# A change to a kernel

A Trainium2 kernel in raw Bass. Each change is traced through the code before it is run; then its result is given, and at the end why.

## The inputs

From the reference program:

~~~python
D_MODEL = 1024
BATCH = 1
SEQ = 256
DEPTH = 2
GRID_W = 64
CTX_LEN = 256
CONV_WIDTH = 3
D_CONV = 512
N_DIFF_HEADS = 4
DIFF_QK_DIM = 64
DIFF_V_DIM = 128
D_ATTN = N_DIFF_HEADS * DIFF_V_DIM
N_FOURIER_GROUPS = 8
FOURIER_GROUP = D_MODEL // N_FOURIER_GROUPS
D_FF = 4 * D_MODEL
Q_BLOCK = 128
ROPE_BASE = 10000.0
LN_EPS = 1e-6
SUBLN_EPS = 1e-5
DEEPNORM_ALPHA = (2.0 * DEPTH) ** 0.25
DEEPNORM_BETA = (8.0 * DEPTH) ** -0.25
N_EVEN = (DEPTH + 1) // 2
N_ODD = DEPTH // 2
COL_CONV = 3 * D_CONV
COL_Q = N_DIFF_HEADS * 2 * DIFF_QK_DIM
COL_K = N_DIFF_HEADS * 2 * DIFF_QK_DIM
COL_V = D_ATTN
Q0 = COL_CONV
K0 = Q0 + COL_Q
V0 = K0 + COL_K
D_IN = V0 + COL_V
N_MIXERS = 2
N_LAYERS_A = (DEPTH + 1) // 2
N_LAYERS_B = DEPTH // 2
FOX_HEADS = 16
FOX_HEAD_DIM = D_MODEL // FOX_HEADS
FOX_IN = 4 * D_MODEL + FOX_HEADS
RET_HEADS = 4
RET_QK_DIM = D_MODEL // RET_HEADS
RET_V_DIM = 2 * D_MODEL // RET_HEADS
RET_CHUNK = 128
N_GROUPS = 4
EXPERTS_PER_GROUP = 8
TOP_K = 2
EPS = 1e-6
def setup_inputs(seed=0):
    out = dict(first_inputs(seed))
    for name, value in second_inputs(seed + 1).items():
        if name != "x":
            out[name + "_2"] = value
    return out
def setup_inputs(seed=0):
    import zlib
    import numpy as np
    out = dict(_drawn_inputs(seed))
    spreads = {}
    factors = {'ada_b': 3.352,
     'lambda_qk': 6.393,
     'subln_g': 8.0,
     'ret_gn_gain_2': 5.215,
     'norm_mix_2': 3.089,
     'router_group_b_2': 5.549,
     'router_expert_b_2': 7.617,
     'norm_final_2': 2.88}
    for name, (base, spread) in spreads.items():
        noise = np.random.default_rng([zlib.crc32(name.encode()), seed]).standard_normal(out[name].shape)
        drawn = base * np.exp(spread * noise) if base else spread * noise
        out[name] = __import__('jax').numpy.asarray(drawn.astype(out[name].dtype))
    for name, factor in factors.items():
        out[name] = (out[name] * factor).astype(out[name].dtype)
    return out
~~~

## The kernel

This version passes the check below. Parts that the changes do not touch are left out, as marked.

~~~python
import math
from contextlib import ExitStack
import numpy as np
import concourse.bass as bass
from concourse import mybir
P = 128
D = 1024
KT = D // P
SEQ = 256
TT = SEQ // P
GRID_W = 64
DEPTH = 2
# ... lines 13 to 35 left out
RING = 4
BANKS = 8
SH1, SC1, G1, SH2, SC2, G2 = (KT * i for i in range(6))
CONSTS = {}
# ... lines 40 to 43 left out
    CONSTS[_name] = (_at, _n)
    _at += _n
N_CONST = _at
# ... lines 47 to 50 left out
VEC2 = {"ln_g": 0, "ln_b": 32, "mix": 64, "ffn": 80, "final": 96, "subln": 104, "conv": 105}
N_VEC2 = 117
ROW_ROUTER = 256
N_ROW = 256 + DEPTH * (GROUPS + E)
NR = GROUPS + E
# ... lines 56 to 78 left out
TILES = {}
_at = 0
for _name, _n in ([("vecs", 2), ("x", 4), ("ada_0", 2), ("z", 4), ("ada_fold_0", 2), ("ada_1", 2),
                   ("ada_fold_1", 2), ("w_in", 8), ("zc", 4), ("w_in_1", 8), ("rope_q", 2),
                   ("w_kv", 8), ("rope_k", 2), ("attn", len(ATTN)), ("mix", 8), ("post1_0", 2), ("mod2_0", 2), ("w1_0", 33), ("w2_0", 8),
                   ("post2_0", 2), ("fold_a", 2), ("mod1_1", 2), ("fold_b", 2), ("dft_in", 8), ("dft_out", 8), ("fourier", 8), ("post1_1", 2), ("fold_c", 1),
                   ("mod2_1", 2), ("w1_1", 33), ("w2_1", 8), ("post2_1", 2),
                   ("fox_norm", 1), ("forget", 1), ("fox_q", 8), ("fox_k", 8), ("fox_v", 4), ("fox_attn", len(FOX)), ("fox_out", 8),
# ... lines 87 to 93 stand in the diff
    f32, f32r, i32, u32 = mybir.dt.float32, mybir.dt.float32r, mybir.dt.int32, mybir.dt.uint32
    ALU, ACT, AX = mybir.AluOpType, mybir.ActivationFunctionType, mybir.AxisListType
    ds = bass.ds
    with ExitStack() as ctx:
        start_of = {}
        def sb(name, shape, dt=f32):
            start_of[name] = -(-nc.sbuf_base // 32) * 32
            return ctx.enter_context(nc.sbuf_tensor(name, shape, dt))[tuple(slice(None) for _ in shape)]
        sems = {}
        def S(name):
            if name not in sems:
                sems[name] = ctx.enter_context(nc.semaphore(name))
            return sems[name]
        dense_w = sb("dense_w", [P, RING, 2, D])
# ... lines 108 to 111 left out
        const = sb("const", [P, N_CONST])
        vec = sb("vec", [P, P + N_VEC2])
        mod = sb("mod", [P, DEPTH, 6 * KT, 2])
# ... lines 115 to 118 left out
        router_w = sb("router_w", [P, DEPTH, KT, NR])
        forget_w = sb("forget_w", [P, KT, FOX_HEADS])
        forget_b = sb("forget_b", [FOX_HEADS, 1])
        small = sb("small", [P, 136])
# ... lines 123 to 127 left out
        def part(t, at, *shape):
            n = int(np.prod(shape))
            v = t[:, at:at + n]
            if len(shape) == 2:
                return v.rearrange("p (a b) -> p a b", a=shape[0])
            if len(shape) == 3:
                return v.rearrange("p (a b c) -> p a b c", a=shape[0], b=shape[1])
            return v
        pieces = ew.rearrange("p (j a r n) -> p j a r n", j=PIECES // 2, a=2, r=2)
        wk = work[:, :]
# ... lines 138 to 175 left out
        w_low = parts("w_low", "dense_w", 0, [RING, 2, D])
# ... lines 177 to 195 left out
        fexp = [part(wk, 6144, 2, 384), part(wk, 9728, 2, 384)]
        fpT = part(wk, 6912, 2, 384)
# ... lines 198 to 203 stand in the diff
        xg_more = part(wk, 3072, KT, P)
        sil = part(wk, 4096, 512)
        hid = part(wk, 4608, 512)
        hidT = part(wk, 5120, 4, P)
        y_high = parts("y_high", "work", 5632, [D])
        y_low = parts("y_low", "work", 9728, [D])
# ... lines 210 to 213 left out
        pickT = parts("pickT", "work", 7680, [TT * P])
        slot_w = small[:, 92:93]
# ... lines 216 to 218 left out
        out_tok = part(wk, 8704, TT, D)
# ... lines 220 to 245 left out
        ffn_gain = sb("ffn_gain", [P, DEPTH * KT])
# ... lines 247 to 251 left out
        tile_ready = S("tile_ready")
# ... lines 253 to 256 left out
        rows_used = S("rows_used")
        def vcol(at):
            return vec[:, at:at + 1]
# ... lines 260 to 266 stand in the diff
                sc, sh = (SC1, SH1) if name[3] == "1" else (SC2, SH2)
                return lambda k: mcol(l, sc + k), lambda k: mcol(l, sh + k)
            at = 16 * l + 8 * (name[4] == "2")
            return lambda k: vcol(P + VEC2["ln_g"] + at + k), lambda k: vcol(P + VEC2["ln_b"] + at + k)
        def out_of(name, n):
            return S("normed"), KT * ALL_NORMS.index(name) + n
        PAIRED = ["mod2_0", "mod2_1", "fox_norm", "ret_norm"]
        def paired(part, name, n):
            return S(f"pair_{part}"), KT * PAIRED.index(name) + n
        def bank(t):
            return ps[t % BANKS]
        def wait_tile(eng, t):
            eng.wait_ge(tile_ready, t + 1)
        def wait_evac(eng, t):
            eng.wait_ge(evacuated[t % BANKS], t // BANKS + 1)
        def open_bank(pe, t, i=0):
            if t >= BANKS:
                pe.wait_ge(evacuated[t % BANKS], t // BANKS + i)
        def evac(ins, t):
            return ins.then_inc(evacuated[t % BANKS], 1)
        WEIGHTS = [("ada", [A["ada_w"][0][:, r * D:(r + 1) * D] for r in range(ADA_PE)], ["ada_0", "ada_1"])]
        WEIGHTS += [("w_in", [A["w_in"][0][:, i * D:(i + 1) * D] for i in range(3)], ["w_in", "w_in_1", "w_kv"]),
                    ("mix", [A["w_out_mix"][0]], ["mix"])]
        for l in range(DEPTH):
            WEIGHTS += [(f"w1_{l}", [A["mlp_w1"][l][:, i * D:(i + 1) * D] for i in range(4)], [(f"w1_{l}", 8 * i + i // 2) for i in range(4)]),
                        (f"w2_{l}", [A["mlp_w2"][l][i * D:(i + 1) * D, :] for i in range(4)], [None, None, None, f"w2_{l}"])]
# ... lines 293 to 316 left out
        for at, (name, i, j) in enumerate(CHUNKS):
# ... lines 318 to 332 left out
        def wait_used(sp, at):
            if LAST_TILE[at] is None:
                sp.wait_ge(rows_used, USED[at])
            else:
                wait_tile(sp, LAST_TILE[at])
        def wait_chunk(eng, at):
            eng.wait_ge(dense_in[at % RING], 16 * (at // RING + 1))
        def split_high(act, at, scale=1.0):
# ... lines 341 to 343 left out
            nc.scalar.activation(HIGH_OF[at], dense_w[:, at % RING], ACT.Copy, scale=scale).then_inc(S("w_high_ready"), 1)
        def split_low(dve, at, scale=None):
            dve.wait_ge(S("w_high_ready"), SPLIT_NO[at])
            high = HIGH_OF[at].bitcast(f32)
            if scale is None:
                ins = nc.vector.tensor_tensor(w_low[:, at % RING], dense_w[:, at % RING], high, ALU.subtract)
            else:
                ins = nc.vector.scalar_tensor_tensor(w_low[:, at % RING], dense_w[:, at % RING], scale, high, ALU.mult, ALU.subtract)
# ... lines 352 to 354 left out
        def load_ada(queue, q):
# ... lines 356 to 358 left out
            queue.dma_start(ada_w[q % HALVES], A["ada_w"][r // 6][k * P:(k + 1) * P, (r % 6) * D:(r % 6 + 1) * D]).then_inc(
# ... lines 360 to 364 left out
        def _(sp):
            def load(at):
                if at >= RING:
                    wait_used(sp, at - RING)
                sp.dma_start(dense_w[:, at % RING], SOURCE[at].rearrange("(k p) n -> p k n", p=P)).then_inc(dense_in[at % RING], 16)
            def load_experts(l, pair, j, swap=None):
                for a in range(2):
                    e = ds(2 * pair + a if swap is None else 2 * pair + swap if a == 0 else 2 * pair + 1 - swap, 1)
                    if j < KT // 2:
                        src = A["expert_w_gu_2"][l, e, j * 2 * P:(j + 1) * 2 * P, :]
                    else:
                        src = A["expert_w_down_2"][l, e, (j - KT // 2) * 2 * P:(j - KT // 2 + 1) * 2 * P, :]
                    sp.dma_start(pieces[:, j, a].rearrange("p r n -> p (r n)"), src.rearrange("e (p r) n -> p (e r n)", r=2)).then_inc(
                        expert_in[2 * j + a], 16)
            sp.dma_start(const[:, 0:N_FIRST], A["consts"][:, 0:N_FIRST]).then_inc(S("in_const"), 16)
            sp.dma_start(x_tok, A["x"][0].rearrange("(t p) d -> p t d", p=P)).then_inc(S("in_x"), 16)
            for at in range(chunk("w_in", 1, 0)):
                load(at)
            sp.dma_start(ctx_tok, A["ctx"][0].rearrange("(t p) d -> p t d", p=P)).then_inc(S("in_ctx"), 16)
            sp.dma_start(const[:, N_FIRST:], A["consts"][:, N_FIRST:]).then_inc(S("in_const_rest"), 16)
# ... lines 385 to 388 left out
            wait_tile(sp, TILES["fold_a"] + 1)
            sp.dma_start(dft, A["dft"]).then_inc(S("in_dft"), 16)
            for at in range(chunk("w1_1", 0, 0), chunk("ret_in", 0, 0)):
                load(at)
            wait_tile(sp, TILES["fox_attn"] + fox_tile(KT - 1, 5))
            for j in range(3):
                load_experts(0, 0, j)
            for l in range(DEPTH):
                wait_tile(sp, TILES["ret_out" if l else "fox_out"] + 7)
                for j in range(3 if l == 0 else 4, PIECES // 2):
                    load_experts(l, 0, j)
# ... lines 400 to 405 stand in the diff
                    for j in range(PIECES // 2):
                        sp.wait_ge(expert_used, PIECES * (PAIRS * l + i - 1) + 2 * j + 2)
                        load_experts(l, i, j, swap)
                if l == 0:
                    for q in range(4):
                        wait_evac(sp, TILES["combine_0"] + q)
                    sp.dma_start(decay, A["decay"].rearrange("p (a b) -> p a b", a=RET_HEADS)).then_inc(S("in_decay"), 16)
# ... lines 413 to 416 left out
                    wait_tile(sp, TILES["ret_g1"] + 7)
# ... lines 418 to 420 left out
            for t in range(TT):
                sp.wait_ge(S("out_act"), t + 1)
                sp.wait_ge(S("out_dve"), t + 1)
                sp.dma_start(out[0, t * P:(t + 1) * P, :], out_tok[:, t]).then_inc(S("out_stored"), 16)
            sp.wait_ge(S("out_stored"), 16 * TT)
        @block.tensor
        def _(pe):
            mm = nc.tensor.matmul
            ident = K("ident")
            def by_rows(name, i, tile, tiles, piece, ready=None, opens=True, closes=True):
                for j in range(RING):
# ... lines 432 to 435 left out
                    for n in range(tiles):
# ... lines 437 to 441 left out
                        if closes and j == RING - 1:
                            last.then_inc(tile_ready, 1)
# ... lines 444 to 467 left out
            def stat(t, weights, src, tiles, ready):
# ... lines 469 to 472 left out
                last.then_inc(tile_ready, 1)
            def squares_ready(name):
                def ready(k):
                    if k % 2 == 0:
                        pe.wait_ge(S("squares"), 4 * ALL_NORMS.index(name) + k // 2 + 1)
# ... lines 478 to 487 left out
            def rms_norm(name):
                stat(TILES[name], K("mean_d"), squares, KT, squares_ready(name))
                keep_warm(TILES[name] + 1, WARM)
# ... lines 491 to 494 left out
            nc.tensor.transpose(bank(t)[:, P:P + N_VEC2], vrow2[0:N_VEC2, :], ident[0:N_VEC2, 0:N_VEC2]).then_inc(tile_ready, 1)
            mm(bank(t + 1)[:, 0:N_ROW], K("ones")[0:1, :], rows_in[0:1, :], start=True, stop=True).then_inc(tile_ready, 1)
            def turn(name, src):
                for q in range(4):
# ... lines 499 to 504 left out
                    last.then_inc(tile_ready, 1)
            def fold_ada(t, *rotations):
                for x, r in enumerate(rotations):
# ... lines 508 to 511 left out
                    last.then_inc(tile_ready, 1)
            pe.wait_ge(S("in_x"), 16)
            turn("x", x_tok)
            def ada(r, then=None):
                for c in range(RING):
                    at = chunk("ada", r, c)
                    wait_chunk(pe, at)
                    for q in range(2):
# ... lines 520 to 526 left out
                        if c == RING - 1:
                            last.then_inc(tile_ready, 1)
# ... lines 529 to 532 left out
                for q in range(2):
# ... lines 534 to 539 left out
                    last.then_inc(tile_ready, 1)
# ... lines 541 to 563 left out
            def swapped(name, raw):
                for b in range(2):
# ... lines 566 to 569 left out
                    last.then_inc(tile_ready, 1)
# ... lines 571 to 582 left out
            for step in range(N_DIFF + 2):
                if step < N_DIFF:
                    pe.wait_ge(S("rope_q_out"), step // 2 + 1)
                    pe.wait_ge(S("rope_k_out"), step // 2 + 1)
                    for qt in range(TT):
                        for c in range(2):
                            t = T0 + diff_tile(step, 2 * qt + c)
                            open_bank(pe, t)
                            mm(bank(t)[:, :], qrot[c][:, step, qt * P:(qt + 1) * P], kall[:, step, :],
                               start=True, stop=True).then_inc(tile_ready, 1)
                if 1 <= step <= N_DIFF:
                    g = step - 1
                    for qt in range(TT):
# ... lines 596 to 600 left out
                        last.then_inc(tile_ready, 1)
# ... lines 602 to 608 left out
                    last.then_inc(tile_ready, 1)
                if step >= 2:
# ... lines 611 to 614 left out
                    mm(bank(t)[:, 0:SEQ], K("mean_v"), sq_o[g % 2], start=True, stop=True).then_inc(tile_ready, 1)
# ... lines 616 to 621 left out
            def mlp(l):
                layer_norm(f"post1_{l}", resid, lambda k: wait_evac(pe, TILES["mix" if l == 0 else "fourier"] + k),
                           fold_last if l else None)
                layer_norm(f"mod2_{l}", h, lambda k: pe.wait_ge(*out_of(f"post1_{l}", k + 1)))
# ... lines 626 to 636 left out
            layer_norm("mod1_1", h, lambda k: pe.wait_ge(*out_of("post2_0", k + 1)), lambda: fold_ada(TILES["fold_b"], 8, 9))
            pe.wait_ge(S("in_dft"), 16)
            for g in range(KT):
                t = TILES["dft_in"] + g
                pe.wait_ge(*out_of("mod1_1", g + 1))
# ... lines 642 to 645 left out
                last.then_inc(tile_ready, 1)
            for g in range(KT):
# ... lines 648 to 655 left out
                last.then_inc(tile_ready, 1)
# ... lines 657 to 666 left out
            for k in range(KT):
                pe.wait_ge(*out_of("fox_norm", k + 1))
                last = mm(bank(t)[0:FOX_HEADS, 0:SEQ], forget_w[:, k, :], u[:, k, :], start=k == 0, stop=k == KT - 1)
            last.then_inc(tile_ready, 1)
# ... lines 671 to 681 left out
            def gate_tile(n):
# ... lines 683 to 690 left out
                last.then_inc(tile_ready, 1)
            for step in range(FOX_HEADS // 2 + 1):
                if step < FOX_HEADS // 2:
                    for a in range(2):
# ... lines 695 to 700 left out
                        last.then_inc(tile_ready, 1)
                for n in FOX_GATES_AT.get(step, ()):
                    gate_tile(n)
                if step >= 1:
                    g = step - 1
                    for a in range(2):
# ... lines 707 to 711 left out
                        last.then_inc(tile_ready, 1)
# ... lines 713 to 723 left out
                    last.then_inc(tile_ready, 1)
            by_rows("fox_out", 0, TILES["fox_out"], 8, columns(fgate_high, fgate_low), lambda j: pe.wait_ge(S("fgate_low"), 2 * j + 2))
            def experts(l):
                out = TILES["ret_out" if l else "fox_out"]
                for q in range(4):
                    t = TILES[f"hn_{l}"] + q
                    tt, half = q % 2, q // 2
                    open_bank(pe, t)
                    for n in range(4):
# ... lines 733 to 735 left out
                        last = nc.tensor.transpose(apart, h[:, k, tt * P:(tt + 1) * P], ident)
                    last.then_inc(tile_ready, 1)
                t = TILES[f"router_{l}"]
                open_bank(pe, t)
# ... lines 740 to 742 left out
                        last = mm(bank(t)[:, tt * NR:(tt + 1) * NR], h[:, k, tt * P:(tt + 1) * P], router_w[:, l, k, :],
                                  start=k == 0 and tt == 0, stop=k == KT - 1 and tt == TT - 1)
# ... lines 745 to 753 stand in the diff
                open_bank(pe, t)
                pe.wait_ge(S("choices"), l + 1)
# ... lines 756 to 759 left out
                mm(bank(t)[:, 2 * E:3 * E], K("ones"), pick_e[:, 2, 1, :], start=False, stop=True).then_inc(tile_ready, 1)
# ... lines 761 to 773 left out
                def gather(half, source):
                    for k in range(4 * half, 4 * half + 4):
                        for tt in range(TT):
                            for x in (hn_high, hn_low):
                                last = mm(free[2 + half][:, (k % 4) * P:(k % 4 + 1) * P], x[:, tt, k * P:(k + 1) * P], source[:, tt, :],
                                          start=tt == 0 and x is hn_high, stop=tt == TT - 1 and x is hn_low)
# ... lines 780 to 782 left out
                def project(rows, loaded, used=None, first=SLOTS):
                    for k in range(KT):
# ... lines 785 to 789 left out
                        if used is not None:
                            last.then_inc(used, 1)
                    return last
                def down(loaded, used=None, first=SLOTS):
                    for f in range(4):
# ... lines 795 to 799 left out
                        if used is not None:
                            last.then_inc(used, 1)
                    return last
                def turn_pick(source, done):
                    for tt in range(TT):
                        last = nc.tensor.transpose(free[1][:, tt * P:(tt + 1) * P], source[:, tt, :], ident)
                    last.then_inc(done, 1)
                def turn_hidden(done):
# ... lines 808 to 814 stand in the diff
                                      start=False, stop=False)
                    return last
                def pending(count):
# ... lines 818 to 824 left out
                with pe.Fori(0, PAIRS) as i:
# ... lines 826 to 867 left out
                    pe.wait_ge(S("xg_act"), count + 1)
                    pe.wait_ge(S("xg_dve"), count + 1)
                    for first in (SLOTS, LARGE):
# ... lines 871 to 876 stand in the diff
            experts(0)
            rms_norm("ret_norm")
            for i, name in enumerate(("ret_q", "ret_k", "ret_v0", "ret_v1")):
                by_rows("ret_in", i, TILES[name], 4 if i in (2, 3) else 8, (tokens if i in (2, 3) else columns)(*second),
                        None if i else pairs_of("ret_norm"))
            pe.wait_ge(S("rotated"), 2)
            for hd in range(RET_HEADS):
                t = TILES["ret_scores"] + hd
                open_bank(pe, t)
# ... lines 886 to 889 left out
                last.then_inc(tile_ready, 1)
            for n in range(8):
                wait_evac(pe, TILES["ret_v0"] + n)
            for n in range(8):
                t = TILES["ret_pv"] + n
                hd = n // 2
                open_bank(pe, t)
# ... lines 897 to 902 left out
                last.then_inc(tile_ready, 1)
# ... lines 904 to 910 left out
                by_rows("ret_in", i, TILES[name], 8, columns(*second))
            for g in range(2):
                eight = slice(KT * g, KT * (g + 1))
# ... lines 914 to 928 stand in the diff
            def copy_out(t, dst, src, func=None, scale=1.0):
                wait_tile(act, t)
                return evac(fn(dst, src, func or ACT.Copy, scale=scale), t)
            def square(name, src, wait_piece):
                for p in range(4):
                    wait_piece(p)
                    fn(squares[:, 2 * p:2 * p + 2, :], src[:, 2 * p:2 * p + 2, :], ACT.Square).then_inc(S("squares"), 1)
            def deviation(dst, t, eps=0):
                wait_tile(act, t)
                at = CONSTS["eps"][0] + eps
                evac(fn(dst, bank(t)[:, 0:SEQ], ACT.Sqrt, bias=const[:, at:at + 1]), t)
            def ln_squares(name):
                square(name, centered, lambda p: act.wait_ge(S("centered"), 4 * NORMS.index(name) + p + 1))
# ... lines 942 to 945 left out
            def token_deviation(n, src):
                act.wait_ge(S("token_mean"), n + 1)
                for tt in range(TT):
                    last = fn(proj[:, 4 * tt:4 * tt + 4, :].rearrange("p k n -> p (k n)"), src[:, tt, :], ACT.Square,
                              bias=small[:, 66 + 8 * n + tt:67 + 8 * n + tt], accum_out=small[:, 68 + 8 * n + tt:69 + 8 * n + tt])
                last.then_inc(S("token_squares"), 1)
                act.wait_ge(S("token_squares"), n + 1)
                at = CONSTS["eps"][0]
                fn(small[:, 70 + 8 * n:72 + 8 * n], small[:, 68 + 8 * n:70 + 8 * n], ACT.Sqrt, scale=1.0 / D,
                   bias=const[:, at:at + 1]).then_inc(S("token_deviation"), 1)
            def ln_out(name, dst, done):
                scale, shift = norm_affine(name)
                for k in range(KT):
                    act.wait_ge(S("standardized"), KT * NORMS.index(name) + k + 1)
                    fn(dst[:, k, :], centered[:, k, :], ACT.Identity, scale=scale(k), bias=shift(k)).then_inc(S(done or "normed"), 1)
# ... lines 961 to 963 left out
            def rms_squares(name, wait_piece):
                square(name, h, wait_piece)
                deviation(rms_rstd, TILES[name])
            def added(name):
                return lambda p: [wait_evac(act, TILES[name] + n) for n in (2 * p, 2 * p + 1)]
            def high_of_u(name, where):
                for k in range(KT):
                    act.wait_ge(*out_of(name, k + 1))
                    fn(pairs[where][:, k, HIGH, :], u[:, k, :], ACT.Copy).then_inc(S("pair_high"), 1)
# ... lines 973 to 981 left out
            act.dma_start(vrow1, A["vec1"]).then_inc(S("in_small"), 16)
            act.dma_start(vrow2[0:N_VEC2, :], A["vec2"]).then_inc(S("in_small"), 16)
            act.dma_start(rows_in[:, :], A["rows"]).then_inc(S("in_small"), 16)
# ... lines 985 to 995 left out
            for k in range(KT):
                act.wait_ge(S("x_made"), k + 1)
                fn(uu_high[:, k, 0, :], uu[:, k, 0, :], ACT.Copy).then_inc(S("uu_high"), 1)
# ... lines 999 to 1010 left out
            for k in range(KT):
                wait_evac(act, TILES["zc"] + k // 2)
                fn(uu[:, k, 1, :], uu[:, k, 1, :], ACT.Identity, scale=mcol(0, SC1 + k, 1), bias=mcol(0, SH1 + k, 1)).then_inc(
                    S("uc_made"), 1)
            for k in range(KT):
                act.wait_ge(S("uc_made"), k + 1)
                fn(uu_high[:, k, 1, :], uu[:, k, 1, :], ACT.Copy).then_inc(S("uu_high"), 1)
# ... lines 1018 to 1032 left out
            for n in range(4):
                fn(cat_high[:, n, :], cat[:, n, :], ACT.Copy).then_inc(S("cat_high"), 1)
            def high_of_head(g):
                act.wait_ge(S("sub_out"), g + 1)
                fn(cat_high[:, 4 + g, :], cat[:, 4 + g, :], ACT.Copy).then_inc(S("cat_high"), 1)
            act.wait_ge(S("lam_sums"), 2)
            fn(small[:, 4:6], small[:, 0:2], ACT.Exp).then_inc(S("lam_exps"), 1)
            T0 = TILES["attn"]
            for step in range(N_DIFF + 2):
                if step < N_DIFF:
                    for n in range(4):
# ... lines 1044 to 1048 left out
                        evac(fn(expd[:, qt, c, :], bank(t)[:, :], ACT.Exp, bias=small[:, 16 + n:17 + n],
                                accum_out=small[:, 24 + n:25 + n]), t)
                if 1 <= step <= N_DIFF:
# ... lines 1052 to 1060 left out
                    fn(sq_o[g % 2], bank(t)[:, 0:SEQ], ACT.Square).then_inc(S("sub_squares"), 1)
# ... lines 1062 to 1076 left out
            def mlp(l):
# ... lines 1078 to 1083 left out
                def squared(i, p):
# ... lines 1085 to 1087 left out
                    fn(hidden[:, n:n + 2, LOW, :], hidden[:, n:n + 2, HIGH, :], ACT.Square).then_inc(S("hidden_square"), 1)
                    act.wait_ge(S("hidden_square"), 16 * l + 4 * i + p + 1)
                    fn(pairs["hidden"][:, n:n + 2, HIGH, :], hidden[:, n:n + 2, LOW, :], ACT.Copy).then_inc(S("hidden_high"), 1)
# ... lines 1091 to 1115 left out
            for g in range(KT):
                t = TILES["dft_out"] + g
                wait_tile(act, t)
                fn(spectrum_high[:, g, :], bank(t)[:, 0:SEQ], ACT.Copy).then_inc(S("spectrum_high"), 1)
# ... lines 1120 to 1124 left out
            rms_squares("fox_norm", lambda p: act.wait_ge(*out_of("post2_1", 2 * p + 2)))
# ... lines 1126 to 1130 left out
            fn(flog[:, 1, :], flog[:, 0, :], ACT.Exp, scale=-1.0).then_inc(S("forget_exp"), 1)
# ... lines 1132 to 1148 left out
            def high_of_gated(g):
                wait_evac(act, T1 + fox_tile(g, 4))
                fn(fgate_high[:, g, :], fgate[:, g, :], ACT.Copy).then_inc(S("fgate_high"), 1)
            T1 = TILES["fox_attn"]
            for step in range(FOX_HEADS // 2 + 1):
                if step < FOX_HEADS // 2:
                    for a in range(2):
# ... lines 1156 to 1160 left out
                        for qt, (c0, nk) in enumerate(((0, P), (P, SEQ))):
                            last = fn(fexp[step % 2][:, a, c0:c0 + nk], bank(t)[:, c0:c0 + nk], ACT.Exp,
                                      bias=small[:, at + qt:at + qt + 1], accum_out=small[:, at + 4 + qt:at + 5 + qt])
# ... lines 1164 to 1184 left out
            def experts(l):
                eps = const[:, CONSTS["eps"][0]:CONSTS["eps"][0] + 1]
                fn(small[:, 90:91], eps, ACT.Sqrt)
                for q in range(4):
                    wait_tile(act, TILES[f"hn_{l}"] + q)
                    at = 80 + 2 * (q // 2) + q % 2
                    fn(part(wk, 4096 + 512 * q, 512), bank(TILES[f"hn_{l}"] + q)[:, :], ACT.Square,
                       accum_out=small[:, at:at + 1]).then_inc(S("hn_moments"), 1)
                act.wait_ge(S("hn_stats"), 2 * l + 1)
                fn(small[:, 86:88], small[:, 84:86], ACT.Sqrt, scale=1.0 / D, bias=eps).then_inc(S("hn_moments"), 1)
                act.wait_ge(S("hn_stats"), 2 * l + 2)
                for q in range(4):
                    fn(hn_part(hn_high, q), bank(TILES[f"hn_{l}"] + q)[:, :], ACT.Copy, scale=small[:, 88 + q % 2:89 + q % 2]).then_inc(S("hn_high"), 1)
                for half in range(2):
                    fn(y_high[:, half * 512:(half + 1) * 512], const[:, 0:512], ACT.Copy, scale=0.0).then_inc(S("y_act"), 1)
                act.wait_ge(S("in_late"), 16 * 5)
                act.wait_ge(S("group_max"), l + 1)
                for tt in range(TT):
                    fn(rt[:, 0 + 4 * tt:4 + 4 * tt], lg[:, tt, 0:GROUPS], ACT.Exp, bias=rt[:, 8 + tt:9 + tt],
                       accum_out=rt[:, 10 + tt:11 + tt]).then_inc(S("group_exp"), 1)
# ... lines 1205 to 1213 left out
                def take_hidT(done):
                    fn(hidT, free[0][:, :].rearrange("p (f n) -> p f n", f=4), ACT.Copy).then_inc(done, 1)
                def take_y(done):
                    for half in range(2):
                        fn(y_high[:, half * 512:(half + 1) * 512], free[2 + half][:, :], ACT.Copy, scale=slot_w).then_inc(done, 1)
# ... lines 1219 to 1221 left out
                with act.Fori(0, PAIRS) as i:
# ... lines 1223 to 1242 left out
                    act.wait_ge(S("hidden_turned"), n + 1)
                    take_hidT(S("hidT_ready"))
# ... lines 1245 to 1250 stand in the diff
                    evac(fn(h[:, 2 * q:2 * q + 2, :], bank(t)[:, :].rearrange("p (k n) -> p k n", k=2), ACT.Copy), t)
            experts(0)
            split("ret_in", 0, 0)
            rms_squares("ret_norm", lambda p: wait_evac(act, TILES["combine_0"] + p))
            split("ret_in", 0, 1)
            high_of_u("ret_norm", "second")
# ... lines 1257 to 1273 left out
            for hd in range(RET_HEADS):
                wait_evac(act, TILES["gn_mean"] + hd)
                fn(rqk[:, 4 * hd:4 * hd + 4, :], ro[:, 4 * hd:4 * hd + 4, :], ACT.Square).then_inc(S("gn_squares"), 1)
# ... lines 1277 to 1282 left out
            def high_of_heads(g):
                for hd in (2 * g, 2 * g + 1):
                    act.wait_ge(S("ret_normed"), hd + 1)
                    for n in range(4 * hd, 4 * hd + 4):
                        fn(rgate_high[:, n, :], rgate[:, n, :], ACT.Copy).then_inc(S("rgate_high"), 1)
# ... lines 1288 to 1296 left out
            high_of_heads(1)
            split("ret_out", 0, 2)
            split("ret_out", 0, 3)
# ... lines 1300 to 1310 stand in the diff
            chain = S("dve_chain")
            n_chain = [0]
            def link(ins):
# ... lines 1314 to 1316 left out
            def over_tiles(v, n):
                return v.unsqueeze(1).broadcast_to([P, n, SEQ])
            def inv_std(dst, t):
                wait_evac(dve, t)
                link(V.reciprocal(dst, dst))
            def low_of_u(name, where):
                for k in range(KT):
                    dve.wait_ge(*out_of(name, k + 1))
# ... lines 1325 to 1330 left out
            def split_ahead(name, i, j, blocks, after=None):
# ... lines 1332 to 1334 left out
                elif after is not None:
# ... lines 1336 to 1339 left out
            def standardize(name, src, idle=None):
                t = TILES[name]
                wait_tile(dve, t)
                if NORMS.index(name):
                    dve.wait_ge(S("standardized"), KT * NORMS.index(name))
# ... lines 1345 to 1348 left out
                dve.wait_ge(S("centered"), 4 * NORMS.index(name) + 4)
# ... lines 1350 to 1386 left out
            def rms_norm(name, gain):
                inv_std(rms_rstd, TILES[name])
                for k in range(KT):
                    V.scalar_tensor_tensor(u[:, k, :], h[:, k, :], gain(k), rms_rstd, ALU.mult, ALU.mult).then_inc(S("normed"), 1)
# ... lines 1391 to 1398 left out
            for n in range(2):
                V.tensor_tensor_reduce(out=small[:, 64:128], in0=rowbc[:, 128 * n:128 * n + 64],
                                       in1=rowbc[:, 128 * n + 64:128 * n + 128], scale=1.0, scalar=0.0,
                                       op0=ALU.mult, op1=ALU.add, accum_out=small[:, n:n + 1]).then_inc(S("lam_sums"), 1)
                dve.wait_ge(S("lam_sums"), n + 1)
            def token_stats(n, src):
                at = 64 + 8 * n
                link(V.tensor_reduce(small[:, at:at + 2], src, AX.X, ALU.add))
                V.tensor_scalar(small[:, at + 2:at + 4], small[:, at:at + 2], -1.0 / D, None, ALU.mult).then_inc(S("token_mean"), 1)
# ... lines 1408 to 1449 left out
            def roped(name, b, raw, scale, at):
# ... lines 1451 to 1453 left out
                V.scalar_tensor_tensor(rope_b, raw, scale, cos, ALU.mult, ALU.mult).then_inc(S("rope_cos_part"), 1)
# ... lines 1455 to 1690 left out
            def experts(l):
# ... lines 1692 to 1698 left out
                dve.wait_ge(S("hn_moments"), 5 * l + 4)
                V.tensor_tensor(small[:, 84:86], small[:, 80:82], small[:, 82:84], ALU.add).then_inc(S("hn_stats"), 1)
                V.tensor_scalar(y_low, const[:, 0:D], 0.0, None, ALU.mult).then_inc(S("y_dve"), 1)
                V.tensor_scalar(pickT, const[:, 0:SEQ], 0.0, None, ALU.mult).then_inc(S("pick_wT_ready"), 1)
                dve.wait_ge(S("hn_moments"), 5 * l + 5)
                V.reciprocal(small[:, 88:90], small[:, 86:88]).then_inc(S("hn_stats"), 1)
                dve.wait_ge(S("hn_stats"), 2 * l + 2)
# ... lines 1706 to 1712 left out
                bias = rowbc[:, ROW_ROUTER + NR * l:ROW_ROUTER + NR * (l + 1)]
# ... lines 1714 to 1824 left out
                def take_pick_wT(done):
                    V.tensor_reduce(slot_w, free[1][:, 0:SEQ], AX.X, ALU.add)
                    V.tensor_scalar(pickT, free[1][:, 0:SEQ], 0.0, None, ALU.is_gt).then_inc(done, 1)
                def take_y(made, at, done):
                    for half in range(2):
                        dve.wait_ge(made, at + half + 1)
                        eight = slice(half * 512, (half + 1) * 512)
# ... lines 1832 to 1844 left out
                with dve.Fori(0, PAIRS) as i:
# ... lines 1846 to 1883 left out
                    take_xg(xg, S("xg_dve"))
                    dve.wait_ge(S("pick_turned"), n + 1)
                    weigh(pick_w, linked, S("pick_w_ready"))
# ... lines 1887 to 1892 stand in the diff
                    evac(V.tensor_copy(h[:, 2 * q:2 * q + 2, :], bank(t)[:, :].rearrange("p (k n) -> p k n", k=2)), t)
                for q in range(4):
                    wait_evac(dve, TILES[f"combine_{l}"] + q)
            experts(0)
            split("ret_in", 0, 0)
            rms_norm("ret_norm", lambda k: vcol(P + VEC2["mix"] + 8 + k))
            split("ret_in", 0, 1)
            low_of_u("ret_norm", "second")
# ... lines 1901 to 1922 left out
            dve.wait_ge(S("in_decay"), 16)
# ... lines 1924 to 1941 left out
            def gate_heads(g):
                for hd in (2 * g, 2 * g + 1):
                    four = slice(4 * hd, 4 * hd + 4)
# ... lines 1945 to 1963 left out
            split("ret_out", 0, 3)
            for j in range(RING):
# ... lines 1966 to 1976 stand in the diff
            for q in range(16):
                load_ada(pool, q)
            wait_tile(pool, TILES["w_in_1"] + 7)
            for c in range(2):
                other = slice((1 - c) * DIFF_QK, (2 - c) * DIFF_QK)
# ... lines 1982 to 1984 left out
            for l in range(DEPTH):
                pool.dma_start(router_w[:, l], A["router_w"][l].rearrange("(k p) n -> p k n", p=P)).then_inc(S("in_late"), 16)
            pool.dma_start(forget_w[:, :, :], A["fox_w_in_2"][0, :, 4 * D:4 * D + FOX_HEADS].rearrange(
                "(k p) n -> p k n", p=P)).then_inc(S("in_late"), 16)
            pool.dma_start(forget_b[:, :], A["fox_b_f_2"].rearrange("a n -> n a")).then_inc(S("in_late"), 16)
            for l in range(DEPTH):
                name = f"mod2_{l}"
                scale, shift = norm_affine(name)
                for k in range(KT):
                    pool.wait_ge(S("standardized"), KT * NORMS.index(name) + k + 1)
                    nc.gpsimd.tensor_scalar(u[:, k, :], centered[:, k, :], scale(k), shift(k), ALU.mult, ALU.add).then_inc(
# ... lines 1996 to 1999 left out
            pool.dma_start(ffn_gain[:, :].rearrange("p (k r) -> p k r", r=2),
                           A["vec2"][VEC2["ffn"]:VEC2["ffn"] + DEPTH * KT, :].rearrange("n q -> (n q)").rearrange(
# ... lines 2002 to 2022 left out
        at, n = CONSTS[name]
# ... lines 2024 to 2081 left out
def declare(nc, arrays):
    A = {k: nc.dram_tensor(f"in_{k}", v.shape, mybir.dt.from_np(v.dtype), kind="ExternalInput").ap()
         for k, v in arrays.items()}
    return A, nc.dram_tensor("out_0", (1, SEQ, D), mybir.dt.float32, kind="ExternalOutput").ap()
def kernel(**inputs):
# ... lines 2087 to 2090 left out
    A, out = declare(nc, arrays)
# ... lines 2092 to 2094 left out
~~~

## The check

Each version is built for the chip and then run in the instruction-level simulator with its race detector on. The run must end, and the outputs must be finite and agree with the reference within bounds. A version can fail by a data race, a semaphore race, a deadlock, NaN or inf, wrong values, a read of memory that it has not written, or a refusal by the build. The simulator fills memory that was never written with NaN and refuses most reads of bytes that still belong to an earlier tile.

## Change 1, to the kernel above

~~~diff
--- before.py
+++ after.py
@@ -87,7 +87,7 @@
                    ("hn_0", 4), ("router_0", 2), ("combine_0", 4),
                    ("ret_norm", 1), ("ret_q", 8), ("ret_k", 8), ("ret_v0", 4), ("ret_v1", 4), ("ret_scores", 4), ("ret_pv", 8), ("gn_mean", 4), ("gn_var", 4), ("ret_g0", 8), ("ret_g1", 8),
                    ("ret_out", 8), ("hn_1", 4), ("router_1", 2), ("combine_1", 4),
-                   ("final_norm", 1), ("final", 4)]):
+                   ]):
     TILES[_name] = _at
     _at += _n
 def build(nc, A, out):
@@ -198,6 +198,7 @@
         cum = part(wk, 8192, SEQ)[0:FOX_HEADS, :]
         ncum = part(wk, 8448, SEQ)[0:FOX_HEADS, :]
         flog = part(wk, 8704, 4, SEQ)[0:FOX_HEADS]
+        gain_row = dense_w[:, 0, 0, :]
         hn_high = parts("hn_high", "work", 0, [TT, D])
         hn_low = parts("hn_low", "u", 0, [TT, D])
         xg = part(wk, 2048, KT, P)
@@ -260,7 +261,7 @@
         def mcol(l, at, c=0):
             return mod[:, l, at, c:c + 1]
         NORMS = ["post1_0", "mod2_0", "post2_0", "mod1_1", "post1_1", "mod2_1", "post2_1"]
-        ALL_NORMS = NORMS + ["fox_norm", "ret_norm", "final_norm"]
+        ALL_NORMS = NORMS + ["fox_norm", "ret_norm"]
         def norm_affine(name):
             l = int(name[-1])
             if name.startswith("mod"):
@@ -400,6 +401,9 @@
                 if l == 0:
                     for j in range(RING):
                         load(chunk("ret_in", 0, j))
+                if l == DEPTH - 1:
+                    sp.dma_start(gain_row, A["vec2"][VEC2["final"]:VEC2["final"] + KT, :].rearrange("q n -> (q n)").unsqueeze(0).broadcast_to(
+                        [P, D])).then_inc(S("in_decay"), 16)
                 sp.wait_ge(S(f"more_known_{l}"), 1)
                 with sp.Fori(1, PAIRS) as i:
                     swap = sp.value_load(more_i[0:1, ds(i + 3 * PAIRS, 1)], min_val=0, max_val=1)
@@ -745,9 +749,14 @@
                 last.then_inc(tile_ready, 1)
                 A0 = TILES[f"combine_{l}"]
                 total, free = [bank(A0 + q) for q in range(4)], [bank(A0 + 4 + q) for q in range(4)]
+                by_tokens = l == DEPTH - 1
                 def take_h(q):
                     open_bank(pe, A0 + q)
-                    mm(total[q][:, :], ident, h[:, 2 * q:2 * q + 2, :].rearrange("p k n -> p (k n)"), start=True, stop=False)
+                    if by_tokens:
+                        for n in range(4):
+                            mm(total[q][:, n * P:(n + 1) * P], h[:, q % 2 * 4 + n, q // 2 * P:(q // 2 + 1) * P], ident, start=n == 0, stop=False)
+                    else:
+                        mm(total[q][:, :], ident, h[:, 2 * q:2 * q + 2, :].rearrange("p k n -> p (k n)"), start=True, stop=False)
                 take_h(0)
                 take_h(1)
                 t = TILES[f"router_{l}"] + 1
@@ -808,7 +817,16 @@
                     for f in range(4):
                         last = nc.tensor.transpose(free[0][:, f * P:(f + 1) * P], every_other(hid, f), ident)
                     last.then_inc(done, 1)
+                def add_tokens(q, stop=False):
+                    for y in (y_high, y_low):
+                        last = mm(total[q][:, :], pickT[:, q // 2 * P:(q // 2 + 1) * P], y[:, q % 2 * 512:(q % 2 + 1) * 512],
+                                  start=False, stop=stop and y is y_low)
+                    return last
                 def add_up():
+                    if by_tokens:
+                        for q in range(4):
+                            last = add_tokens(q)
+                        return last
                     for k in range(KT):
                         for y in (y_high, y_low):
                             last = mm(total[k // 2][:, (k % 2) * SEQ:(k % 2 + 1) * SEQ], y[:, k * P:(k + 1) * P], pickT,
@@ -871,6 +889,10 @@
                         with pe.If(first_rows == first):
                             down(loaded, expert_used, first)
                 pending((PAIRS + 1) * (l + 1))
+                if by_tokens:
+                    for q in range(4):
+                        add_tokens(q, True).then_inc(tile_ready, 1)
+                    return
                 add_up()
                 for q in range(4):
                     mm(total[q][:, 0:2], ident, zrow[:, 0:2], start=False, stop=True).then_inc(tile_ready, 1)
@@ -914,15 +936,6 @@
                 by_rows("ret_out", g, TILES["ret_out"], 8, columns(rgate_high[:, eight], rgate_low[:, eight]),
                         lambda j: pe.wait_ge(S("rgate_low"), KT * g + 2 * j + 2), g == 0, g == 1)
             experts(1)
-            rms_norm("final_norm")
-            pe.wait_ge(*out_of("final_norm", KT))
-            for q in range(4):
-                t = TILES["final"] + q
-                open_bank(pe, t)
-                for n in range(4):
-                    k = (q % 2) * 4 + n
-                    last = nc.tensor.transpose(bank(t)[:, n * P:(n + 1) * P], u[:, k, (q // 2) * P:(q // 2 + 1) * P], ident)
-                last.then_inc(tile_ready, 1)
         @block.scalar
         def _(act):
             fn = nc.scalar.activation
@@ -1245,6 +1258,9 @@
                     act.wait_ge(expert_used, PIECES * n + PIECES)
                     act.wait_ge(S("pick_wT_ready"), (PAIRS + 1) * l + i + 2)
                     take_y(S("y_act"))
+                if l == DEPTH - 1:
+                    fn(small[:, 90:91], eps, ACT.Sqrt)
+                    return
                 for q in (0, 2):
                     t = TILES[f"combine_{l}"] + q
                     wait_tile(act, t)
@@ -1300,11 +1316,18 @@
             for j in range(RING):
                 split("ret_out", 1, j)
             experts(1)
-            rms_squares("final_norm", lambda p: wait_evac(act, TILES["combine_1"] + p))
+            for q in range(4):
+                t = TILES["combine_1"] + q
+                wait_tile(act, t)
+                at = 80 + 2 * (q % 2) + q // 2
+                fn(part(wk, 512 * q, 512), bank(t)[:, :], ACT.Square, accum_out=small[:, at:at + 1]).then_inc(S("hn_moments"), 1)
+            act.wait_ge(S("hn_stats"), 5)
+            at = CONSTS["eps"][0]
+            fn(small[:, 86:88], small[:, 84:86], ACT.Sqrt, scale=1.0 / D, bias=const[:, at:at + 1]).then_inc(S("hn_moments"), 1)
+            act.wait_ge(S("hn_stats"), 6)
             for q in (0, 2):
-                t = TILES["final"] + q
-                wait_tile(act, t)
-                fn(out_tok[:, q // 2, 0:512], bank(t)[:, :], ACT.Copy).then_inc(S("out_act"), 1)
+                wait_evac(act, TILES["combine_1"] + q)
+                fn(out_tok[:, q // 2, 0:512], out_tok[:, q // 2, 0:512], ACT.Copy, scale=small[:, 88 + q // 2:89 + q // 2]).then_inc(S("out_act"), 1)
         @block.vector
         def _(dve):
             V = nc.vector
@@ -1887,6 +1910,8 @@
                     dve.wait_ge(S("added"), n + 1)
                     take_pick_wT(S("pick_wT_ready"))
                     take_y(S("y_act"), 2 * ((PAIRS + 1) * l + i + 1), S("y_dve"))
+                if l == DEPTH - 1:
+                    return
                 for q in (1, 3):
                     t = TILES[f"combine_{l}"] + q
                     wait_tile(dve, t)
@@ -1966,11 +1991,21 @@
                 split("ret_out", 1, j)
             add_to_h("ret_out")
             experts(1)
-            rms_norm("final_norm", lambda k: vcol(P + VEC2["final"] + k))
+            dve.wait_ge(S("in_decay"), 32)
+            for q in range(4):
+                t = TILES["combine_1"] + q
+                eight = slice(q % 2 * 512, (q % 2 + 1) * 512)
+                wait_tile(dve, t)
+                evac(V.tensor_tensor(out_tok[:, q // 2, eight], bank(t)[:, :], gain_row[:, eight], ALU.mult), t)
+            dve.wait_ge(S("hn_moments"), 14)
+            V.tensor_tensor(small[:, 84:86], small[:, 80:82], small[:, 82:84], ALU.add).then_inc(S("hn_stats"), 1)
+            dve.wait_ge(S("hn_moments"), 15)
+            V.reciprocal(small[:, 88:90], small[:, 86:88]).then_inc(S("hn_stats"), 1)
+            dve.wait_ge(S("hn_stats"), 6)
             for q in (1, 3):
-                t = TILES["final"] + q
-                wait_tile(dve, t)
-                V.tensor_copy(out_tok[:, q // 2, 512:1024], bank(t)[:, :]).then_inc(S("out_dve"), 1)
+                wait_evac(dve, TILES["combine_1"] + q)
+                V.tensor_scalar(out_tok[:, q // 2, 512:1024], out_tok[:, q // 2, 512:1024], small[:, 88 + q // 2:89 + q // 2], None,
+                                ALU.mult).then_inc(S("out_dve"), 1)
         @block.gpsimd
         def _(pool):
             pool.wait_ge(S("mod_ready"), 1)
~~~

### Trace

1. The hunks in order.
 - `TILES` loses `final_norm` and `final`.
 - `gain_row` becomes a name for `dense_w[:, 0, 0, :]`.
 - `ALL_NORMS` loses its last name.
 - SP loads `gain_row` in layer 1, counted on `in_decay`.
 - PE `take_h` gets a token-major form for layer 1.
 - `add_tokens` and `add_up` get the matching form.
 - PE ends layer 1 with four `add_tokens(q, True)` and no `zrow` matmul.
 - The PE final norm and transposes go.
 - ScalarE `experts(1)` returns early after a dummy Sqrt into `small[:, 90:91]`.
 - ScalarE then squares the four `combine_1` banks into work 0..2047, takes the root, and scales `out_tok` in place.
 - VectorE `experts(1)` returns early; it multiplies the banks by the gain into `out_tok`, sums, takes the reciprocal, and scales.

2. Tables. The removed names stand last in `TILES` and last in `ALL_NORMS`, so every earlier tile number and every `KT * ALL_NORMS.index(name)` count keeps its value. The waits on `squares`, `normed` and the `final` tiles leave together with their increments in all three engine blocks.

3. Load of `gain_row`. Source rows 96..103 of `vec2`, flattened "q n -> (q n)", give 1024 values with d = 128*k + p. The old gain was `vcol(P + 96 + k)`, column k of the transposed `vec2`, which has the same order. The destination is [128, 1024] and the source repeats, which the Trainium skill permits for a DMA.

 Can slot 0 still be in use? `w_low` lies over `dense_w` at 0, so the `ret_out` matmuls read it. SP has already passed `wait_tile(sp, TILES["ret_out" if l else "fox_out"] + 7)`, and those matmuls finish in order. Both splits precede the matmuls. In layer 0 the same ring takes `ret_in` while the experts run, so the `dense_w` ring is not the experts' own storage. This closes.

4. `in_decay`. The decay DMA adds 16, the gain DMA 16 more. Could the gain fill VectorE's `wait_ge(S("in_decay"), 16)`? It is issued only after `ret_out + 7`, whose operand `rgate` depends on VectorE work after that wait. The final wait of 32 needs both full counts. Closed.

5. `take_h` in layer 1. For q = 0 it multiplies `h[:, 0..3, 0:128]` as stationary by `ident`, giving [token, feature] in columns 0..511. For q = 1, k is 4..7 with tokens 0..127; for q = 3, k is 4..7 with tokens 128..255. `start=n == 0` clears the bits of the whole bank. Columns 128..511 then find clear bits and are overwritten, as the Trainium skill's page on PSUM describes for a later matmul without the flag. Only one group owns each `total` bank, so no second clearing falls in the middle.

6. `add_tokens`. Stationary `pickT[:, q//2*128 ...]` is [slot, token]; moving `y[:, q%2*512 ...]` is [slot, 512]. The output is [128, 512], exactly one bank. The old form computed the transpose of the same product from the same two operands. `add_up` still returns the last matmul. In the last round `stop` is true only on `y_low`, whose increment raises `tile_ready`: four increments for four `combine_1` tiles, as before.

7. Statistics. Each expert layer adds 5 to `hn_moments` and 2 to `hn_stats`, so the tail begins at 10 and 4. Four squares bring 14; VectorE waits 14, adds, and raises `hn_stats` to 5. ScalarE waits 5 and its root brings 15. VectorE waits 15 and its reciprocal brings 6. Both engines wait 6. There is no cycle.

 Columns: q = 0, 1, 2, 3 write 80, 82, 81, 83. The sum of 80:82 and 82:84 pairs 80 with 82 (tokens 0..127) and 81 with 83 (tokens 128..255). The squares read the bank before the gain, as an RMS norm needs. The scale is 1/D, and `88 + q // 2` picks the token tile.

8. Work overlaps. The squares go to 512*q, work 0..2047, which is `hn_high`. Its PE readers are the gathers, all before `combine_1`'s last matmuls, and ScalarE waits for the tile. Closed.

 `out_tok` is 8704..10751 and `y_low` is 9728..10751, so `out_tok[:, 1]` lies on `y_low`. Can VectorE overwrite `y_low` while PE still reads it? q = 0 and 1 write 8704..9727, outside it. q = 2 writes 9728..10239 after tile 2, while PE at q = 3 reads `y[:, 512:1024]`, 10240..10751. q = 3 writes that half after tile 3. `y_high` (5632..6655) and `pickT` (7680..7935) are outside. The overlap is safe by halves.

9. `out_tok` handoff. VectorE writes all four parts and evacuates each. ScalarE scales q = 0 and 2 after `wait_evac`; VectorE scales q = 1 and 3 after its own. SP needs one count from each engine per token tile: `out_act` and `out_dve` reach 1 after q = 0 and 1, then 2 after q = 2 and 3. Every half is stored after scaling.

10. Early returns. The skipped copies back to `h` and the skipped VectorE waits on `combine_1` evacuation served only the removed norm. Each bank still gets exactly one evacuation, now always from VectorE, so `wait_evac` sees the count it expects. `small[:, 90:91]` is only a dummy destination.

11. Shared bank. For each q, ScalarE runs `fn(part(wk, 512 * q, 512), bank(t)[:, :], ACT.Square, ...)` and VectorE runs `V.tensor_tensor(out_tok[...], bank(t)[:, :], ...)`. Both wait only for the tile. Nothing orders the two reads, and both can begin at once on bank `combine_1 + q`. Does this fail? By bytes, both accesses only read; the sole writer is PE, ordered by `tile_ready`, and no later tile writes the bank. The Trainium skill states that on silicon a ScalarE read with a VectorE read in one bank and quadrant does raise a collision. The check is the simulator's race detector. Nothing printed shows whether it counts two reads of a bank as a conflict, so this stays open as the one real risk.

12. Operands. VectorE takes one PSUM and one SBUF input, both [128, 512], and writes SBUF. ScalarE reads PSUM and writes SBUF. No GpSimd or DMA operand lies in PSUM. `gain_row` needs no new space.

13. Weighing. Layout, counts, flags and overlaps all agree, and no deadlock or unwritten read appears. The riskiest new access in terms of data is `out_tok[:, 1]` over `y_low`, closed by `wait_tile(dve, t)` together with the half that each q reads. The unordered pair of bank reads in step 11 is the only candidate for a failure; as two reads, it changes no value in a model that orders writes. The forecast is a pass, with a bank conflict as the alternative.

Verdict before the run: it passes the check (chance of passing: 64 in 100).

### Result

The version failed with a data race.

~~~text
PsumBankConflict: PSUM bank conflict (core 0): Activation READ(bank5) and the earlier DVE READ(bank5) both use PSUM bank 5, partitions 0-31, and nothing orders them: the earlier instruction is DVE instruction #1508 and engine Activation is only synchronized with DVE instructions through #1507.
Prior Instruction I-13671 : DVE TensorTensor wait:S[tile_ready]>=382 out=[dt.float32@work_set+8704:[[11776, 128], [1, 512]]] in=[dt.float32@bank5_set:[[512, 128], [1, 512]], dt.float32@dense_w_set:[[8192, 128], [1, 512]]] op=AluOpType.mult  update:S[evacuated_5]++1
Current Instruction I-11397 : ACT Activation wait:S[tile_ready]>=382 out=[dt.float32@work_set:[[11776, 128], [1, 512]], dt.float32@small_set+80:[[136, 128], [1, 1]]] in=[dt.float32@bank5_set:[[512, 128], [1, 512]], 0, 1, 0] func=ActivationFunctionType.Square  update:S[hn_moments]++1
~~~

## Why change 1 failed

Another version passed the same check. Against the failing version:

~~~diff
--- before.py
+++ after.py
@@ -1996,6 +1996,7 @@
                 t = TILES["combine_1"] + q
                 eight = slice(q % 2 * 512, (q % 2 + 1) * 512)
                 wait_tile(dve, t)
+                dve.wait_ge(S("hn_moments"), 10 + q + 1)
                 evac(V.tensor_tensor(out_tok[:, q // 2, eight], bank(t)[:, :], gain_row[:, eight], ALU.mult), t)
             dve.wait_ge(S("hn_moments"), 14)
             V.tensor_tensor(small[:, 84:86], small[:, 80:82], small[:, 82:84], ALU.add).then_inc(S("hn_stats"), 1)
~~~

After the last expert round both engines read each `combine_1` bank. ScalarE runs `fn(part(wk, 512 * q, 512), bank(t)[:, :], ACT.Square, ...)` and VectorE runs `evac(V.tensor_tensor(out_tok[:, q // 2, eight], bank(t)[:, :], gain_row[:, eight], ALU.mult), t)`. Each is held only by `wait_tile` on the same tile. The message shows both with `S[tile_ready]>=382` on bank 5, and says that Activation is synchronized with DVE only through #1507, while the read is #1508. The deciding rule is in the message and on the skill's PSUM page: two engines in one bank and quadrant need an order, reads included.

The repair adds `dve.wait_ge(S("hn_moments"), 10 + q + 1)`. Layer 0's five increments and layer 1's first five make 10, and square q brings 11 + q, so the VectorE read of bank q starts only after ScalarE's read of it has completed. No cycle arises: the four squares wait on tiles alone, and `hn_stats` is awaited after them. This cures the fault.

A chip could be harmed too. The PSUM page reports ScalarE-read with VectorE-read raising `PSUM_COLLISION` on 20/20 executes when their streams overlapped, with colliding readers mostly getting wrong data. This kernel on a chip: not run.

The trace in hindsight. Step 11 found the exact pair, cited the rule and left the pair open. Its remarks that "both accesses only read" and that nothing printed shows whether the race detector counts two reads are true. The PSUM page nevertheless settles the matter for the chip, reads against reads included, so the pair was a fault in the kernel whatever the detector counts. Step 13 went wrong: it named `out_tok[:, 1]` over `y_low` as the riskiest access in terms of data, and rested the pass on "a model that orders writes", a model that nothing had established.

Before the run, the two `wait_tile` calls with no semaphore between the engines were enough. The copies that layer 1 now skips by its early returns show the contrast: `for q in (0, 2)` on ScalarE and `for q in (1, 3)` on VectorE gave each bank one reader.

Step 10's remark that each bank gets one evacuation is true but orders only what follows VectorE's read. The counts in step 7 hold: 14 and 15 on `hn_moments`, 5 and 6 on `hn_stats`.

To carry over. When a change lets ScalarE and VectorE both read the PSUM tile that formerly one of them evacuated, look for a semaphore from one read to the other; a common wait on the producing matmul does not order them, and two reads of one bank and quadrant conflict.
